# A change to a kernel

A Trainium2 kernel in Tile. Each change is traced through the code before it is run; then its result is given, and at the end why.

## The inputs

From the reference program:

~~~python
D_MODEL = 1024
BATCH = 1
SEQ = 1024
DEPTH = 2
N_A_LAYERS = DEPTH // 2
N_B_LAYERS = DEPTH - N_A_LAYERS
MLA_HEADS = 8
QK_NOPE = 128
QK_ROPE = 64
V_HEAD = 128
Q_LORA = 512
KV_LORA = 256
ROPE_THETA = 10000.0
DIFF_HEADS = 8
DIFF_HEAD = 64
DIFF_V = 2 * DIFF_HEAD
LAMBDA_STD = 0.1
D_FF = ((8 * D_MODEL // 3 + 255) // 256) * 256
EPS = 1e-6
Q_BLOCK = 128
NEG_INF = -1e30
kernel_name = "yoco_mla_diffattn_alibi_swiglu"
_drawn_inputs = setup_inputs
def setup_inputs(seed: int = 0) -> dict:
    key = jax.random.key(seed)
    ks = jax.random.split(key, 32)
    def w(k, shape, fan_in):
        return jax.random.normal(k, shape, jnp.float32) * (fan_in ** -0.5)
    def gain(k, shape):
        return 1.0 + 0.02 * jax.random.normal(k, shape, jnp.float32)
    nA, nB = N_A_LAYERS, N_B_LAYERS
    return {
        "x": jax.random.normal(ks[0], (BATCH, SEQ, D_MODEL), jnp.float32),
        "positions": jnp.broadcast_to(jnp.arange(SEQ, dtype=jnp.int32)[None, :], (BATCH, SEQ)),
        "attn_norm": gain(ks[1], (DEPTH, D_MODEL)),
        "ffn_norm": gain(ks[2], (DEPTH, D_MODEL)),
        "final_norm": gain(ks[3], (D_MODEL,)),
        "mla_w_dq": w(ks[4], (nA, D_MODEL, Q_LORA), D_MODEL),
        "mla_q_norm": gain(ks[5], (nA, Q_LORA)),
        "mla_w_uq": w(ks[6], (nA, Q_LORA, MLA_HEADS * (QK_NOPE + QK_ROPE)), Q_LORA),
        "mla_w_dkv": w(ks[7], (nA, D_MODEL, KV_LORA + QK_ROPE), D_MODEL),
        "mla_kv_norm": gain(ks[8], (nA, KV_LORA)),
        "mla_w_ukv": w(ks[9], (nA, KV_LORA, MLA_HEADS * (QK_NOPE + V_HEAD)), KV_LORA),
        "mla_w_o": w(ks[10], (nA, MLA_HEADS * V_HEAD, D_MODEL), MLA_HEADS * V_HEAD),
        "diff_kv_norm": gain(ks[11], (D_MODEL,)),
        "diff_w_k": w(ks[12], (D_MODEL, DIFF_HEADS * 2 * DIFF_HEAD), D_MODEL),
        "diff_w_v": w(ks[13], (D_MODEL, DIFF_HEADS * DIFF_V), D_MODEL),
        "diff_w_q": w(ks[14], (nB, D_MODEL, DIFF_HEADS * 2 * DIFF_HEAD), D_MODEL),
        "diff_lambda_q1": LAMBDA_STD * jax.random.normal(ks[15], (nB, DIFF_HEAD), jnp.float32),
        "diff_lambda_k1": LAMBDA_STD * jax.random.normal(ks[16], (nB, DIFF_HEAD), jnp.float32),
        "diff_lambda_q2": LAMBDA_STD * jax.random.normal(ks[17], (nB, DIFF_HEAD), jnp.float32),
        "diff_lambda_k2": LAMBDA_STD * jax.random.normal(ks[18], (nB, DIFF_HEAD), jnp.float32),
        "diff_subln": gain(ks[19], (nB, DIFF_V)),
        "diff_w_o": w(ks[20], (nB, DIFF_HEADS * DIFF_V, D_MODEL), DIFF_HEADS * DIFF_V),
        "ffn_w_gate_up": w(ks[21], (DEPTH, D_MODEL, 2 * D_FF), D_MODEL),
        "ffn_w_down": w(ks[22], (DEPTH, D_FF, D_MODEL), D_FF),
    }
def setup_inputs(seed=0):
    import zlib
    import numpy as np
    out = dict(_drawn_inputs(seed))
    spreads = {}
    factors = {'attn_norm': 4.331,
     'final_norm': 8.993,
     'mla_q_norm': 8.0,
     'mla_kv_norm': 8.0,
     'diff_kv_norm': 3.66,
     'diff_lambda_k2': 3.642,
     'diff_subln': 39.089,
     'ffn_norm': 8.0,
     'diff_lambda_q1': 3.07,
     'diff_lambda_k1': 4.261}
    for name, (base, spread) in spreads.items():
        noise = np.random.default_rng([zlib.crc32(name.encode()), seed]).standard_normal(out[name].shape)
        drawn = base * np.exp(spread * noise) if base else spread * noise
        out[name] = __import__('jax').numpy.asarray(drawn.astype(out[name].dtype))
    for name, factor in factors.items():
        out[name] = (out[name] * factor).astype(out[name].dtype)
    return out
~~~

## The kernel

This version passes the check below. Parts that the changes do not touch are left out, as marked.

~~~python
# ... lines 1 to 4 stand in the diff
from concourse import mybir
from concourse.masks import make_identity
from concourse._compat import with_exitstack
F32 = mybir.dt.float32
F32R = mybir.dt.float32r
I32 = mybir.dt.int32
AF = mybir.ActivationFunctionType
ALU = mybir.AluOpType
AX = mybir.AxisListType
PSUM = bass.MemoryType.PSUM
DRAM = bass.MemoryType.DRAM
P = 128
D = 1024
S = 1024
HF = 512
KT = D // P
HEADS = 8
# ... lines 22 to 25 left out
NQ = Q_LORA // P
NC_ = KV_LORA // P
ROPE_THETA = 10000.0
D_FF = 2816
NJ = D_FF // P
# ... lines 31 to 38 left out
def _parts(value, bits, n):
    out = []
    for _ in range(n):
        m, e = np.frexp(value)
        part = float(np.ldexp(np.trunc(np.ldexp(m, bits)), int(e) - bits))
# ... lines 44 to 46 left out
def _two_pi_parts():
# ... lines 48 to 50 left out
    for _ in range(8):
        unit = Fraction(2) ** grid
        part = (rest // unit) * unit
# ... lines 54 to 58 left out
def trunk(ctx: ExitStack, tc: tile.TileContext, A: dict, dbg: dict | None = None):
    nc = tc.nc
    dbg = dbg or {}
    def pool(name, bufs=1, stack=ctx, **kw):
        return stack.enter_context(tc.tile_pool(name=name, bufs=bufs, **kw))
    const = pool("const")
    dram = pool("dram", space=DRAM)
    mm = pool("mm", 3, space=PSUM)
    ident = const.tile([P, P], F32, name="ident")
# ... lines 68 to 73 left out
    def gain(which, k):
        c = GAINS[which] + k
        return gains[:, c : c + 1]
    rt = dict(reuse_waits="tile")
    o_hi = dram.tile([HEADS, P, S], F32R, name="o_hi")
    o_lo = dram.tile([HEADS, P, S], F32R, name="o_lo")
    h_spill = dram.tile([2, KT, P, HF], F32, name="h_spill")
    def bank(name="ps"):
        return mm.tile([P, HF], F32, name=name, tag="mm")
    def f32(ap):
        return ap.bitcast(F32)
    def move(dst, src):
        nc.sync.dma_start(out=f32(dst), in_=f32(src))
    def split(dst_hi, dst_lo, src, scale=1.0, sub=None):
        nc.scalar.activation(dst_hi, src, AF.Copy, scale=scale)
        if isinstance(scale, float) and scale == 1.0:
            (sub or nc.vector).tensor_tensor(dst_lo, src, f32(dst_hi), ALU.subtract)
        else:
            nc.vector.scalar_tensor_tensor(dst_lo, src, scale, f32(dst_hi), ALU.mult, ALU.subtract)
    def mm3(ps, parts):
        n = len(parts)
        for i, (lh, ll, rh, rl) in enumerate(parts):
# ... lines 96 to 99 left out
    def rsqrt(v, w):
        y, z, t = (small.tile([P, w], F32, name=n, tag=f"{n}{w}") for n in ("rsy", "rsz", "rst"))
        nc.vector.tensor_scalar(y.bitcast(I32), v.bitcast(I32), -0.5, 1597463007.0, ALU.mult, ALU.add)
        nc.vector.tensor_tensor(z, y, y, ALU.mult)
        nc.vector.tensor_tensor(z, z, v, ALU.mult)
        nc.vector.tensor_scalar(t, z, 0.375, -1.25, ALU.mult, ALU.add)
        nc.vector.tensor_tensor(t, t, z, ALU.mult)
        nc.vector.scalar_tensor_tensor(y, t, 1.875, y, ALU.add, ALU.mult)
        nc.vector.tensor_tensor(z, y, y, ALU.mult)
        nc.vector.tensor_tensor(z, z, v, ALU.mult)
        nc.vector.tensor_scalar(z, z, -0.5, 1.5, ALU.mult, ALU.add)
        nc.vector.tensor_tensor(y, y, z, ALU.mult)
        return y
    def mm3_steps(ps, parts, every):
        n = len(parts)
        for i, (lh, ll, rh, rl) in enumerate(parts):
            nc.tensor.matmul(ps, lhsT=lh, rhs=rh, start=i == 0, stop=False)
            nc.tensor.matmul(ps, lhsT=lh, rhs=rl, start=False, stop=False)
            nc.tensor.matmul(ps, lhsT=ll, rhs=rh, start=False, stop=i == n - 1)
            if (i + 1) % every == 0 and i + 1 < n:
                yield
    class Norm:
# ... lines 122 to 139 stand in the diff
                nc.tensor.matmul(ps[:, 64 * j : 64 * j + 64], lhsT=self.ss[:, j * P : (j + 1) * P], rhs=ones, start=True, stop=True)
# ... lines 141 to 154 stand in the diff
    l0 = ExitStack()
    keep = pool("keep", stack=l0)
    cqh = [[keep.tile([P, HF], F32R, name=f"cqh{k}{f}") for f in range(2)] for k in range(NQ)]
    cql = [[keep.tile([P, HF], F32R, name=f"cql{k}{f}") for f in range(2)] for k in range(NQ)]
    ckh = [[keep.tile([P, HF], F32R, name=f"ckh{k}{f}") for f in range(2)] for k in range(NC_)]
    ckl = [[keep.tile([P, HF], F32R, name=f"ckl{k}{f}") for f in range(2)] for k in range(NC_)]
    with tc.using_default_side("right"):
        late = pool("late", stack=l0)
# ... lines 163 to 167 left out
    right = ExitStack()
    with tc.using_default_side("right"):
        tmpa = pool("tmpa", 5, stack=right)
        tabs = pool("tabs", stack=right)
        wa_p = pool("wa", stack=right)
        xs = pool("xs", 8, stack=right)
    mm2 = pool("mm2a", 5, stack=right, space=PSUM)
    def trig_tables():
        w = S // 4
        c4 = tabs.tile([P, S], F32, name="c4")
        s4 = tabs.tile([P, S], F32, name="s4")
# ... lines 179 to 233 left out
    NA = 7
# ... lines 235 to 240 left out
    for k in range(KT):
        xt[k] = load_x(0, k)
        raw = wa_p.tile([P, NA * P], F32, name="war", tag="war", bufs=3)
# ... lines 244 to 253 left out
    for f in range(2):
        tok = slice(f * HF, (f + 1) * HF)
        acc = [mm2.tile([P, HF], F32, name="acc", tag="mm2") for _ in range(5)] + [bank() for _ in range(2)]
        norm = Norm(tmpa, D, adder=nc.gpsimd)
        for k in range(KT):
            if (f, k) == (0, 2):
                c4, s4, cs = trig_tables()
# ... lines 261 to 266 left out
            for n in range(NA):
                cols = slice(n * P, (n + 1) * P)
# ... lines 269 to 274 left out
        for which, dim, lo_n, n_t, dst_h, dst_l in (("q", Q_LORA, 0, NQ, cqh, cql), ("kv", KV_LORA, NQ, NC_, ckh, ckl)):
            norm = Norm(tmpa, dim, fast=f == 1)
# ... lines 277 to 297 left out
    for g in range(2):
        ws = []
        for i in range(2):
            raw = wa_p.tile([P, NQ * P], F32, name="wrr", tag="war", bufs=3)
# ... lines 302 to 310 left out
                ps = mm2.tile([P, HF], F32, name="psr", tag="mm2")
# ... lines 312 to 343 left out
    PAIRW = 2 * P
    wp = pool("w0", 2, stack=l0, **rt)
    qk = pool("qk0", 2, stack=l0, **rt)
    vp = pool("v0", 16, stack=l0, **rt)
    att = pool("att0", 2, stack=l0, **rt)
    scp = pool("sc0", 2, stack=l0, space=PSUM, **rt)
    tpp = pool("tp0", 1, stack=l0, space=PSUM, **rt)
    class Transposed:
        def __init__(self, pool_):
            self.pool, self.hi, self.lo = pool_, {}, {}
        def take(self, p, qt):
            qs = slice((qt % 2) * P, (qt % 2 + 1) * P)
            for g in range(0, qt + 1, 4):
                n = min(4, qt + 1 - g)
                if g not in self.hi:
                    self.hi[g] = self.pool.tile([P, 4, PAIRW], F32R, name="pth", tag="pth", bufs=3)
                    self.lo[g] = self.pool.tile([P, 4, PAIRW], F32R, name="ptl", tag="ptl", bufs=3)
# ... lines 361 to 365 left out
        def values(self, ps, vh, vl, c):
            last = 2 * c + 1
# ... lines 368 to 376 left out
    def weight(src, width, pool_):
        raw = pool_.tile([P, width], F32, name="wraw", tag=f"wraw{width}")
# ... lines 379 to 383 left out
    heads = {}
    def project0(h):
        st = heads.setdefault(h, {})
        def prep():
            st["wq"] = weight(A["wuqn"][h], NQ * P, wp)
            st["wk"] = weight(A["wuk"][h], NC_ * P, wp)
            for nm in ("q", "k"):
                for part in ("h", "l"):
                    st[nm + part] = qk.tile([P, S], F32R, name=nm + part, tag=nm + part)
            st["qr"] = qk.tile([P, S], F32R, name="qr", tag="qr")
            for part in range(4):
                move(st["qr"][part * 32 : (part + 1) * 32], qr_d[part, h])
        def proj(nm, f):
            tok = slice(f * HF, (f + 1) * HF)
            wh, wl = st["w" + nm]
            srch, srcl, n = (cqh, cql, NQ) if nm == "q" else (ckh, ckl, NC_)
            ps = bank("psp")
            yield from mm3_steps(ps, [(wh[:, k * P : (k + 1) * P], wl[:, k * P : (k + 1) * P], srch[k][f], srcl[k][f]) for k in range(n)], 2)
            split(st[nm + "h"][:, tok], st[nm + "l"][:, tok], ps)
# ... lines 403 to 421 left out
        st = heads[h]
        w = (qt + 1) * P
        q = slice(qt * P, (qt + 1) * P)
        ps = scp.tile([P, S], F32, name="sc", tag="sc")
# ... lines 426 to 442 left out
    def out0(h, c, tr):
        st, even = heads[h], heads[h - h % 2]
        ps = bank("pso")[:, :PAIRW]
# ... lines 446 to 450 left out
        cols = slice(c * PAIRW, (c + 1) * PAIRW)
        move(o_hi[h, :, cols], oh)
        move(o_lo[h, :, cols], ol)
    def attention(units, scores, out, project, att_pool, early, ahead, in_flight, score_us, chain_us, free_us, evac_us=1.6):
# ... lines 455 to 479 left out
        def fill():
# ... lines 481 to 487 left out
        scored, outs, trs, done = [], [], {}, set()
# ... lines 489 to 544 left out
        def do_out():
            nonlocal now
            o = outs[0]
            wait = next(o[3], "end")
# ... lines 549 to 553 left out
        with tc.manual_schedule(engines={mybir.EngineType.PE}):
            while True:
                can = [(f(), d) for f, d in ((can_score, do_score), (can_transpose, do_transpose), (can_out, do_out))]
                can = [(t, d) for t, d in can if t is not None]
# ... lines 558 to 560 left out
                elif budget:
                    fill()
                    now += 1.3
                elif can:
                    now = min(t for t, _ in can)
                else:
                    break
    units0 = [(h, qt) for h in range(HEADS) for qt in range(8)]
    attention(units0, scores0, out0, project0, att, 2, 3, 2, lambda qt: 0.27 * (qt + 1),
              lambda qt: 1.6 + 0.45 * (qt + 1), lambda qt: 0.9 + 0.28 * (qt + 1))
    l0.close()
    tail = ExitStack()
    xa = pool("xa", stack=tail, **rt)
# ... lines 574 to 581 stand in the diff
        def __init__(self, where, **names):
            self.where, self.names, self.turn = where, names, {}
        def tile(self, shape, dtype, name, tag, bufs=None):
            places = self.names[tag]
# ... lines 586 to 592 stand in the diff
        hp = pool(f"h{layer}", stack=body, **rt)
        z2 = pool(f"z2{layer}", stack=body, **rt)
        mm2 = pool(f"mmf{layer}", stack=body, space=PSUM, **rt)
        def zpool(place):
            return z1 if int(place[1:]) < 10 else z2
        tags = Tags(zpool, ss=("z10", "z11"), t=("z12", "z13"), r=("z9",), res=("z0", "z1", "z2", "z3"),
                    st=("z4", "z5", "z6", "z7"), s1=("z0", "z1", "z2"))
        def htile(n, f, name="h"):
            return hp.tile([P, HF], F32, name=name, tag=f"h{n}{f}")
        def xtile(i, s):
            where = xa if in_xa(i, s) else xb
# ... lines 604 to 610 stand in the diff
            return t
        def acc_a():
            return mm2.tile([P, HF], F32, name="pa", tag="pa", bufs=3)
        def acc_c():
            return mm2.tile([P, HF], F32, name="pc", tag="pc", bufs=2)
        h = [[None] * KT for _ in range(2)]
        x = [[None] * 4 for _ in range(7)]
        norms = []
        for f in range(2):
            tok = slice(f * HF, (f + 1) * HF)
            ot = []
            for k in range(KT):
                a, b = xtile(5 * f + k // 4, k % 4)
                move(a, o_h[k, :, tok])
                move(b, o_l[k, :, tok])
                ot.append((a, b))
            norm = Norm(tags, D, fast=f == 1)
            for n in range(KT):
                ws = []
                for i in range(2):
                    r = raw(A[f"wo{layer}"][n, :, i * HF : (i + 1) * HF])
                    w = wtile()
                    split(*w, r)
                    ws.append(w)
                res = tags.tile([P, HF], F32, "res", "res")
                nc.sync.dma_start(out=res, in_=resid[f, n])
                ps = acc_a()
                mm3(ps, [(*(t[:, (k % 4) * P : (k % 4 + 1) * P] for t in ws[k // 4]), *ot[k]) for k in range(KT)])
                t = h[f][n] = htile(n, f)
                nc.vector.tensor_tensor(t, ps, res, ALU.add)
                nc.sync.dma_start(out=h_mid[f, n], in_=t)
                norm.add(t)
            norms.append(norm)
            if f == 0:
                r = norm.finish()
                for k in range(KT):
                    t = h[0][k]
                    nc.vector.scalar_tensor_tensor(t, t, gain(f"ffn{layer}", k), r, ALU.mult, ALU.mult)
# ... lines 649 to 658 stand in the diff
                return self.b[i]
            def sub(self, dst, a, b):
                w = self.np * P
                nc.gpsimd.tensor_tensor(dst[:, :w], a[:, :w], b[:, :w], ALU.subtract)
# ... lines 663 to 673 stand in the diff
                    elif j == 4:
                        src = self.sub(b(1), b(3), b(1))
                    elif j == 6:
# ... lines 677 to 685 stand in the diff
            wh, wl = cols.get(i)
            n = len(xs[i])
            for k, (xh, xl) in enumerate(xs[i]):
                c = slice(k * P, (k + 1) * P)
                nc.tensor.matmul(ps, lhsT=wh[:, c], rhs=xh, start=start and k == 0, stop=False, skip_group_check=not start)
                nc.tensor.matmul(ps, lhsT=wh[:, c], rhs=xl, start=False, stop=False, skip_group_check=not start)
                nc.tensor.matmul(ps, lhsT=wl[:, c], rhs=xh, start=False, stop=k == n - 1, skip_group_check=not start)
        def up(j):
            cols = Columns([A["wgu"][layer, j, :, b] for b in range(4)], 4)
            m = j % 2
            s1 = tags.tile([P, HF], F32, "s1", "s1") if j < 3 else htile(4 + m, 1, "s1")
            a = acc_a()
            product(a, 0, cols, x)
            nc.scalar.activation(s1, a, AF.Copy)
            yield
            b = bank("pb")
            product(b, 1, cols, x)
# ... lines 703 to 706 left out
            s2 = htile(m, 0, "s2")
            nc.scalar.activation(s2, a, AF.Copy)
            yield
            c = acc_c()
            product(c, 3, cols, x)
            s5 = htile(4 + m, 0, "s5")
            nc.scalar.activation(s5, c, AF.Copy)
            yield
            product(a, 4, cols, x, start=False)
            nc.vector.tensor_tensor(s5, s5, a, ALU.add)
            yield
            product(c, 5, cols, x, start=False)
            nc.vector.tensor_tensor(s2, s2, c, ALU.add)
            nc.vector.tensor_tensor(s2, s2, s1, ALU.mult)
            nc.sync.dma_start(out=act_d[j, 0], in_=s2)
            yield
            product(a, 6, cols, x, start=False)
            sg = htile(m, 1, "sg")
            nc.scalar.activation(sg, a, AF.Silu)
# ... lines 726 to 742 stand in the diff
            yield
            b = bank("pb")
            product(b, 1, cols, xs)
            add(h11, b)
            yield
            product(a, 2, cols, xs, start=False)
            add(h12, a)
            yield
            c = acc_c()
            product(c, 3, cols, xs)
            add(h22, c)
            yield
            product(a, 4, cols, xs, start=False)
            add(h22, a)
            yield
            product(c, 5, cols, xs, start=False)
            add(h12, c)
            yield
# ... lines 761 to 782 stand in the diff
            xs[i].append(t)
        r = norms[1].finish()
        ups = [up(j) for j in range(NJ)]
        for j in range(2):
            next(ups[j]), next(ups[j])
        for k in range(4):
            a21, a22 = h[1][k], h[1][k + 4]
            for t, kk in ((a21, k), (a22, k + 4)):
# ... lines 791 to 835 stand in the diff
            nc.sync.dma_start(out=A["dbg"][h], in_=f32(o_hi[h]))
        return
    dist_d = dram.tile([HEADS, P, S], F32, name="dist_d")
    lam = const.tile([P, 1], F32, name="lam")
    subg = const.tile([P, 1], F32, name="subg")
    def positions_and_lambda(z):
# ... lines 842 to 844 left out
        posq = const.tile([P, KT], I32, name="posq")
        nc.sync.dma_start(out=posq, in_=A["posq"])
        qhf, qlf = (const.tile([P, KT], F32, name="q" + part) for part in ("hi", "lo"))
        parts(posq, KT, (qhf, qlf))
        for c in range(2):
            posk = z.tile([P, HF], I32, name="posk", tag="z0")
            nc.sync.dma_start(out=posk, in_=A["positions"][0:1, c * HF : (c + 1) * HF].partition_broadcast(P))
            khf = z.tile([P, HF], F32, name="khi", tag="z1")
            klf = z.tile([P, HF], F32, name="klo", tag="z2")
            parts(posk, HF, (khf, klf))
            for qt in range(4 * c, 8):
# ... lines 856 to 858 left out
                nc.vector.tensor_scalar(dn[:, :w], khf[:, :w], qhf[:, qt : qt + 1], 65536.0, ALU.subtract, ALU.mult)
                nc.vector.tensor_scalar(d2[:, :w], klf[:, :w], qlf[:, qt : qt + 1], None, ALU.subtract)
                nc.vector.tensor_tensor(dn[:, :w], dn[:, :w], d2[:, :w], ALU.add)
                if qt // 4 == c:
                    nc.gpsimd.affine_select(
                        out=dn[:, w - P : w], in_=dn[:, w - P : w], pattern=[[-1, P]], base=0, channel_multiplier=1,
                        compare_op=ALU.is_ge, fill=NEG,
# ... lines 866 to 868 left out
        nc.sync.dma_start(out=lv[:, : 4 * 64], in_=A["lams"].partition_broadcast(P))
        ls, le = (const.tile([P, 2], F32, name=n) for n in ("ls", "le"))
        for i in range(2):
            pr = lv[:, 256 + 64 * i : 320 + 64 * i]
            nc.vector.tensor_tensor(pr, lv[:, 128 * i : 128 * i + 64], lv[:, 128 * i + 64 : 128 * i + 128], ALU.mult)
            nc.vector.tensor_reduce(ls[:, i : i + 1], pr, AX.X, ALU.add)
        nc.scalar.activation(le, ls, AF.Exp)
# ... lines 876 to 906 stand in the diff
        c = GAINS[which] + k0
        m = n // 2
        out = []
        for i in range(2):
            raw = z1.tile([P, HF], F32, name="wr", tag=f"z{i}")
            nc.sync.dma_start(out=raw, in_=src[:, i * HF : (i + 1) * HF])
            wh = z1.tile([P, HF], F32R, name="wh", tag=f"z{2 + 2 * t + i}")
            wl = z1.tile([P, HF], F32R, name="wl", tag=f"z{6 + 2 * t + i}")
            r3 = raw.rearrange("p (k c) -> p k c", k=m)
            g = gains[:, c + i * m : c + (i + 1) * m].unsqueeze(2).to_broadcast([P, m, width])
            nc.gpsimd.tensor_tensor(r3, r3, g, ALU.mult)
# ... lines 918 to 949 stand in the diff
                qa = qk.tile([P, HF], F32R, name="qa", tag="qs", bufs=12)
                qb = qk.tile([P, HF], F32R, name="qb", tag="qs", bufs=12)
                nc.scalar.activation(qa[a], ps[a], AF.Copy, scale=qscale)
                nc.vector.scalar_tensor_tensor(qb[a], ps[a], qscale, f32(qa[a]), ALU.mult, ALU.subtract)
# ... lines 954 to 959 stand in the diff
        def vproj(kt):
            f, c = kt // 4, slice((kt % 4) * P, (kt % 4 + 1) * P)
            ps = bank("psv")[:, :PAIRW]
            yield from mm3_steps(ps, [(hn1[f][k][0][:, c], hn1[f][k][1][:, c],
                                       *(t[:, (k % 2) * PAIRW : (k % 2 + 1) * PAIRW] for t in st["wv"][k // 2])) for k in range(KT)], 4)
            vh = vp.tile([P, PAIRW], F32R, name="vh", tag="vh")
            vl = vp.tile([P, PAIRW], F32R, name="vl", tag="vl")
# ... lines 967 to 975 stand in the diff
    def scores1(h, qt):
        st = heads[h]
        w = (qt + 1) * P
        slope = 2.0 ** -(h + 1)
        dn = att.tile([P, S], F32, name="dn", tag="dn")
        nc.sync.dma_start(out=dn[:, :w], in_=dist_d[qt, :, :w])
        q = slice((qt % 4) * P, (qt % 4 + 1) * P)
        pr = []
        for j in range(2):
            qa, qb = st["q"][j, qt // 4]
            ps = scp.tile([P, S], F32, name="sc", tag="sc")
# ... lines 987 to 1002 left out
    def out1(h, c, tr):
        st, even = heads[h], heads[h - h % 2]
        ps = bank("pso")[:, :PAIRW]
# ... lines 1006 to 1010 left out
        done = st.setdefault("chunks", set())
# ... lines 1012 to 1015 left out
        cols = slice(f * HF, (f + 1) * HF)
        o = st["o"][:, cols]
        norm = Norm(att, 2 * 64)
        norm.add(o)
        yield 2.5
        r = norm.finish()
        nc.vector.scalar_tensor_tensor(o, o, subg[:, 0:1], r, ALU.mult, ALU.mult)
        oh = att.tile([P, HF], F32R, name="oh", tag="os")
        ol = att.tile([P, HF], F32R, name="ol", tag="os")
        split(oh, ol, o, sub=nc.gpsimd)
        move(o_hi[h, :, cols], oh)
        move(o_lo[h, :, cols], ol)
    def order1(h):
        return range(8) if h % 2 == 0 or h == HEADS - 1 else range(7, -1, -1)
    attention([(h, qt) for h in range(HEADS) for qt in order1(h)], scores1, out1, project1, att, 2, 2, 1,
              lambda qt: 0.22 * (qt + 1), lambda qt: 4.6 + 1.0 * (qt + 1), lambda qt: 1.2 + 0.42 * (qt + 1))
    l1.close()
    if dbg.get("stop") == "att1":
# ... lines 1034 to 1045 stand in the diff
    k, cols = w.shape
    return w.reshape(k // P, P, cols // n, n).transpose(2, 1, 0, 3).reshape(cols // n, P, k // P * n)
def layout(inputs):
    i = {k: np.asarray(v) for k, v in inputs.items()}
    c = np.ascontiguousarray
    out = {}
    out["x"] = c(i["x"][0].T.reshape(KT, P, 2, HF).transpose(2, 0, 1, 3))
    out["positions"] = c(i["positions"])
    out["posq"] = c(i["positions"].reshape(KT, P).T)
    col = lambda g: g.reshape(-1, P).T
    out["gains"] = c(np.concatenate([
# ... lines 1057 to 1083 left out
def kernel(**inputs):
# ... lines 1085 to 1088 left out
    A = {n: nc.dram_tensor(n, a.shape, mybir.dt.from_np(a.dtype), kind="ExternalInput").ap() for n, a in arrays.items()}
    A["out"] = nc.dram_tensor("out", (2, KT, P, HF), F32, kind="ExternalOutput").ap()
# ... lines 1091 to 1095 left out
~~~

## The check

Each version is built for the chip and then run in the instruction-level simulator with its race detector on. The run must end, and the outputs must be finite and agree with the reference within bounds. A version can fail by a data race, a semaphore race, a deadlock, NaN or inf, wrong values, a read of memory that it has not written, or a refusal by the build. The simulator fills memory that was never written with NaN and refuses most reads of bytes that still belong to an earlier tile. Tile gives a tile its slot at its first write; tiles of one tag take their slots in the order in which the code first writes them, while other ready work may be reordered; a deadlock over slots is found when the kernel is built.

## Change 1, to the kernel above

~~~diff
--- before.py
+++ after.py
@@ -1,4 +1,5 @@
 from contextlib import ExitStack
+from itertools import chain
 import numpy as np
 import concourse.bass as bass
 import concourse.tile as tile
@@ -122,18 +123,19 @@
         def __init__(self, tmp, dim, fast=False, adder=None, tag="t"):
             self.tmp, self.dim, self.fast, self.ss, self.tag = tmp, dim, fast, None, tag
             self.adder = adder or nc.vector
-        def add(self, src):
+        def add(self, src, adder=None):
             if self.ss is None:
                 self.ss = self.tmp.tile([P, HF], F32, name="ss", tag="ss", bufs=2)
                 nc.scalar.activation(self.ss, src, AF.Square)
             else:
                 sq = self.tmp.tile([P, HF], F32, name="sq", tag=self.tag)
                 nc.scalar.activation(sq, src, AF.Square)
-                self.adder.tensor_tensor(self.ss, self.ss, sq, ALU.add)
+                (adder or self.adder).tensor_tensor(self.ss, self.ss, sq, ALU.add)
         def finish(self, ahead=100):
             with tc.high_priority(offset=ahead):
-                return self._finish()
-        def _finish(self):
+                self.invert()
+                return self.spread()
+        def invert(self):
             n = HF // P
             ps = bank("psn")
             for j in range(n):
@@ -141,14 +143,16 @@
             v = small.tile([P, n], F32, name="ms", tag="ms")
             sums = ps.rearrange("p (j c) -> p j c", c=64)[:, :n, 0]
             nc.vector.tensor_scalar(v, sums, 1.0 / self.dim, EPS, ALU.mult, ALU.add)
-            y = rsqrt(v, n)
+            self.y = rsqrt(v, n)
+        def spread(self):
+            n = HF // P
             if self.fast:
                 r = bank("psr")
                 for j in range(n):
-                    nc.tensor.matmul(r[:, j * P : (j + 1) * P], lhsT=y[:, j : j + 1].to_broadcast([P, P]), rhs=ident, start=True, stop=True)
+                    nc.tensor.matmul(r[:, j * P : (j + 1) * P], lhsT=self.y[:, j : j + 1].to_broadcast([P, P]), rhs=ident, start=True, stop=True)
                 return r
             rd = dram.tile([n, P], F32, name="rd")
-            nc.sync.dma_start(out=rd.rearrange("j p -> p j"), in_=y)
+            nc.sync.dma_start(out=rd.rearrange("j p -> p j"), in_=self.y)
             r = self.tmp.tile([P, HF], F32, name="rms", tag="r", bufs=2)
             nc.sync.dma_start(out=r, in_=rd.rearrange("(o j) p -> o (j p)", o=1).partition_broadcast(P))
             return r
@@ -574,8 +578,8 @@
     z1 = pool("z1", stack=tail, **rt)
     act_d = dram.tile([NJ, 2, P, HF], F32, name="act_d")
     h_mid = dram.tile([2, KT, P, HF], F32, name="h_mid")
-    GROUPS = ((0, 1, 2), (3, 4, 5), (6, 7, 8), (9, 10))
-    SLOTS = (0, 1, 2, 3, 0, 1, 2, 3, 0, 1, 0)
+    GROUPS = ((0, 1), (2, 3, 4), (5, 6, 7), (8, 9, 10))
+    SLOTS = (0, 1, 2, 3, 0, 1, 2, 3, 0, 1, 2)
     def in_xa(i, s):
         return s >= 2 or i == 0
     class Tags:
@@ -586,7 +590,7 @@
             i = self.turn[tag] = self.turn.get(tag, -1) + 1
             place = places[i % len(places)]
             return self.where(place).tile(shape, dtype, name=name, tag=place)
-    def block_tail(layer, o_h, o_l, resid, last, side_work=None):
+    def block_tail(layer, o_h, o_l, resid, last, side_work=None, ahead=None, meanwhile=None):
         body = ExitStack()
         xb = pool(f"xb{layer}", stack=body, **rt)
         wp = pool(f"wf{layer}", 8, stack=body, **rt)
@@ -604,7 +608,7 @@
             return [where.tile([P, HF], F32R, name=f"x{part}", tag=f"x{i}{s}{part}") for part in "hl"]
         def wtile():
             return [wp.tile([P, HF], F32R, name="w" + part, tag="w" + part, bufs=8) for part in "hl"]
-        def raw(src, np_=4):
+        def raw(src=None, np_=4):
             t = wp.tile([P, HF], F32, name="wr", tag="wr", bufs=7)
             if src is not None:
                 nc.sync.dma_start(out=t[:, : np_ * P], in_=src)
@@ -649,10 +653,9 @@
                     x[k // 4][k % 4] = xtile(k // 4, k % 4)
                     split(*x[k // 4][k % 4], t)
         class Columns:
-            MADE = (0, 1, 3, 2, 4, 5, 6)
-            def __init__(self, srcs, np_):
-                self.srcs, self.np, self.made, self.forms = srcs, np_, 0, [None] * 7
-                self.b = [None] * 4
+            def __init__(self, srcs, np_, order=(0, 1, 3, 2, 4, 5, 6), kept=()):
+                self.srcs, self.np, self.order, self.kept = srcs, np_, iter(order), kept
+                self.forms, self.b = [None] * 7, [None] * 4
             def block(self, i):
                 if self.b[i] is None:
                     self.b[i] = raw(self.srcs[i], self.np)
@@ -663,11 +666,10 @@
                 return dst
             def get(self, i):
                 while self.forms[i] is None:
-                    j = self.MADE[self.made]
-                    self.made += 1
+                    j = next(self.order)
                     b = self.block
                     if j == 3:
-                        self.t = raw(None)
+                        self.t = raw()
                         src = self.sub(self.t, b(1), b(0))
                     elif j == 2:
                         src = self.sub(self.t, b(3), self.t)
@@ -677,9 +679,9 @@
                         src = self.sub(self.t, b(2), self.t)
                     else:
                         src = b({0: 0, 1: 2, 5: 3}[j])
-                    w = slice(0, self.np * P)
-                    hi, lo = wtile()
-                    split(hi[:, w], lo[:, w], src[:, w])
+                    w = self.np * P
+                    hi, lo = (t[:, :w] for t in (self.kept[j]() if j in self.kept else wtile()))
+                    split(hi, lo, src[:, :w])
                     self.forms[j] = hi, lo
                 return self.forms[i]
         def product(ps, i, cols, xs, start=True):
@@ -726,17 +728,19 @@
             nc.vector.tensor_tensor(s5, s5, sg, ALU.mult)
             nc.sync.dma_start(out=act_d[j, 1], in_=s5)
             yield
+        def wd(g, n, *how):
+            p0, np_ = GROUPS[g][0], len(GROUPS[g])
+            return Columns([A["wd"][layer, n, :, b, p0 : p0 + np_, :].rearrange("p k c -> p (k c)") for b in range(4)], np_, *how)
+        def add(t, ps):
+            nc.vector.tensor_tensor(t, t, ps, ALU.add)
         def down(g, n, xs):
-            p0, np_ = GROUPS[g][0], len(GROUPS[g])
-            cols = Columns([A["wd"][layer, n, :, b, p0 : p0 + np_, :].rearrange("p k c -> p (k c)") for b in range(4)], np_)
+            cols = wd(g, n)
             if g == 0:
                 for f in range(2):
                     for m in (n, n + 4):
                         h[f][m] = htile(m, f)
                         nc.sync.dma_start(out=h[f][m], in_=h_mid[f, m])
             h11, h12, h21, h22 = h[0][n], h[0][n + 4], h[1][n], h[1][n + 4]
-            def add(t, ps):
-                nc.vector.tensor_tensor(t, t, ps, ALU.add)
             a = acc_a()
             product(a, 0, cols, xs)
             add(h11, a)
@@ -761,22 +765,102 @@
             product(a, 6, cols, xs, start=False)
             add(h21, a)
             yield
+        def down_last(g, xs):
+            norms = [Norm(tags, D, fast=True) for _ in range(2)]
+            kept = []
+            for n in range(4):
+                own = {i: lambda i=i: xtile(2 * n + i // 6, 3) for i in (4, 6)} if n < 3 else ()
+                cols = wd(g, n, (3, 0, 5, 2, 1, 4, 6), own)
+                kept.append(cols)
+                h11, h12, h21, h22 = h[0][n], h[0][n + 4], h[1][n], h[1][n + 4]
+                c = acc_c()
+                product(c, 3, cols, xs)
+                add(h22, c)
+                a = acc_a()
+                product(a, 0, cols, xs)
+                add(h11, a)
+                product(c, 5, cols, xs, start=False)
+                add(h12, c)
+                product(a, 2, cols, xs, start=False)
+                add(h12, a)
+                norms[0].add(h12, nc.gpsimd)
+                add(h21, a)
+                add(h22, a)
+                b = bank("pb")
+                product(b, 1, cols, xs)
+                add(h11, b)
+                norms[0].add(h11, nc.gpsimd if n < 3 else None)
+                cols.get(6)
+            banks = {}
+            def second(n, i):
+                if i == 4:
+                    banks[n] = acc_a()
+                product(banks[n], i, kept[n], xs, start=i == 4)
+            def done(n, i, adder=None):
+                t = h[1][n + 4 if i == 4 else n]
+                add(t, banks[n])
+                norms[1].add(t, adder)
+            with tc.manual_schedule(engines={mybir.EngineType.PE, mybir.EngineType.DVE}):
+                second(0, 4), second(1, 4)
+                norms[0].invert()
+                done(0, 4, nc.gpsimd)
+                done(1, 4, nc.gpsimd)
+                second(2, 4), second(0, 6)
+                done(2, 4, nc.gpsimd)
+                first = last(0, h[0], norms[0].spread(), raw)
+                second(1, 6)
+                done(0, 6, nc.gpsimd)
+                next(first)
+                second(3, 4)
+                done(1, 6, nc.gpsimd)
+                next(first)
+                second(2, 6)
+                done(3, 4, nc.gpsimd)
+                next(first)
+                second(3, 6)
+                done(2, 6, nc.gpsimd)
+                next(first)
+                done(3, 6)
+                next(first)
+                fill = meanwhile() if meanwhile is not None else iter(())
+                next(fill, None), next(fill, None)
+                next(first)
+                norms[1].invert()
+                next(fill, None), next(fill, None)
+                next(first)
+                r = norms[1].spread()
+                for _ in chain(first, fill):
+                    pass
+            for _ in last(1, h[1], r, raw):
+                pass
         def sums(a11, a12, a21, a22, s1, s2, s4, eng):
             eng[0].tensor_tensor(s1, a21, a22, ALU.add)
+            yield
             eng[0].tensor_tensor(s2, s1, a11, ALU.subtract)
+            yield
             eng[1].tensor_tensor(a21, a11, a21, ALU.subtract)
+            yield
             eng[1].tensor_tensor(s4, a12, s2, ALU.subtract)
-            return [a11, a12, s2, s1, a21, s4, a22]
+            yield
         stage_sets = [[f"z{i}" for i in range(7)], [f"z{i}" for i in range(7, 14)]]
         staged = {}
-        def stage(p, places=None):
-            if places is None:
-                places = stage_sets[0]
-                stage_sets.reverse()
-            t = [(hp if q[0] == "h" else zpool(q)).tile([P, HF], F32, name="stg", tag=q) for q in places]
+        def stage(p):
+            stage_sets.reverse()
+            t = [zpool(q).tile([P, HF], F32, name="stg", tag=q) for q in stage_sets[0]]
             for i, (f, j) in enumerate(((0, 2 * p), (0, 2 * p + 1), (1, 2 * p), (1, 2 * p + 1))):
                 nc.sync.dma_start(out=t[i], in_=act_d[j, f])
-            staged[p] = sums(*t, (nc.gpsimd, nc.gpsimd))
+            a11, a12, a21, a22, s1, s2, s4 = t
+            staged[p] = [a11, a12, s2, s1, a21, s4, a22]
+            yield from sums(*t, (nc.gpsimd, nc.gpsimd))
+        def prepare(xs, free, pairs):
+            for p in free:
+                yield from stage(p)
+                for i in range(7):
+                    place(xs, p, i)
+                    if i % 2:
+                        yield
+            for p in pairs:
+                yield from stage(p)
         def place(xs, p, i, sub=None):
             t = xtile(i, SLOTS[p])
             split(*t, staged[p][i], sub=sub)
@@ -791,45 +875,44 @@
                 nc.vector.scalar_tensor_tensor(t, t, gain(f"ffn{layer}", kk), r, ALU.mult, ALU.mult)
             s1, s2 = (tags.tile([P, HF], F32, "st", "st") for _ in range(2))
             a11, a12 = h[0][k], h[0][k + 4]
-            forms = sums(a11, a12, a21, a22, s1, s2, a12, (nc.vector, nc.gpsimd))
+            forms = [a11, a12, s2, s1, a21, a12, a22]
+            for _ in sums(a11, a12, a21, a22, s1, s2, a12, (nc.vector, nc.gpsimd)):
+                pass
             for i in range(2, 7):
                 x[i][k] = xtile(i, k)
                 split(*x[i][k], forms[i], sub=nc.vector if i < 4 else nc.gpsimd)
         for j in range(NJ):
             if j == 6 and side_work is not None:
                 side_work(z1)
-            if j == NJ - 2:
-                stage(0), stage(1), stage(2, ("h20", "h60", "h21", "h61", "h30", "h70", "h31"))
+            if j == NJ - 8:
+                side = chain(*(stage(p) for p in GROUPS[0]))
             xs = [[] for _ in range(7)]
             done = 2 if j < 2 else 0
             for _ in ups[j]:
+                if j >= NJ - 8 and done % 2:
+                    next(side, None)
                 if j == NJ - 1:
                     for p in GROUPS[0]:
                         place(xs, p, done)
                 done += 1
-        norms = [Norm(tags, D, fast=True) for _ in range(2)]
-        for g in range(len(GROUPS)):
+        for g in range(len(GROUPS) - 1):
             after = [[] for _ in range(7)]
-            more = GROUPS[g + 1] if g + 1 < len(GROUPS) else ()
+            taken = [SLOTS[p] for p in GROUPS[g]]
+            free = [p for p in GROUPS[g + 1] if SLOTS[p] not in taken]
+            more = [p for p in GROUPS[g + 1] if p not in free]
+            side = prepare(after, free, more)
             for n in range(4):
-                if n == 1 and more:
-                    stage(more[0])
-                    for i in range(7):
-                        place(after, more[0], i, nc.gpsimd)
-                    for p in more[1:]:
-                        stage(p)
                 i = 0
                 for _ in down(g, n, xs):
+                    next(side, None)
                     if n == 3:
-                        for p in more[1:]:
+                        for p in more:
                             place(after, p, i)
                     i += 1
-                if not more:
-                    for f in range(2):
-                        for m in (n, n + 4):
-                            norms[f].add(h[f][m])
             xs = after
-        last(h, [norm.finish() for norm in norms])
+        if ahead is not None:
+            ahead()
+        down_last(len(GROUPS) - 1, xs)
         return body
     if dbg.get("stop") == "att0":
         for h in range(HEADS):
@@ -876,31 +959,6 @@
         nc.vector.tensor_tensor(lam, le[:, 0:1], le[:, 1:2], ALU.subtract)
         nc.vector.tensor_scalar(lam, lam, LAMBDA_INIT, None, ALU.add)
         nc.vector.tensor_scalar(subg, gain("sub", 0), 1.0 - LAMBDA_INIT, None, ALU.mult)
-    hn1 = [[None] * KT for _ in range(2)]
-    def last0(h, rs):
-        places = [(i, s) for i in range(7) for s in (2, 3)] + [(0, 0), (0, 1)]
-        for f in range(2):
-            for k in range(KT):
-                nc.sync.dma_start(out=h_spill[f, k], in_=h[f][k])
-        for f in range(2):
-            for k in range(KT):
-                t = z1.tile([P, HF], F32, name="hnt", tag=f"z{k % 4}")
-                nc.vector.tensor_tensor(t, h[f][k], rs[f], ALU.mult)
-                i, s = places[8 * f + k]
-                hn1[f][k] = [xa.tile([P, HF], F32R, name="a" + part, tag=f"x{i}{s}{part}") for part in "hl"]
-                split(*hn1[f][k], t, sub=nc.gpsimd if k % 2 else nc.vector)
-    block_tail(0, o_hi, o_lo, A["x"], last0, positions_and_lambda).close()
-    if dbg.get("stop") == "l0":
-        nc.sync.dma_start(out=A["dbg"], in_=h_spill.rearrange("f k p t -> k p f t"))
-        tail.close()
-        return
-    l1 = ExitStack()
-    qk = pool("qk1", 4, stack=l1, **rt)
-    vp = pool("v1", 10, stack=l1, **rt)
-    att = pool("att1", 2, stack=l1, **rt)
-    scp = pool("sc1", 2, stack=l1, space=PSUM, **rt)
-    tpp = pool("tp1", 1, stack=l1, space=PSUM, **rt)
-    heads.clear()
     turn1 = [0]
     def weight1(src, which, k0, n, width):
         t = turn1[0] = 1 - turn1[0]
@@ -918,32 +976,84 @@
             split(wh, wl, raw)
             out.append((wh, wl))
         return out
+    hn1 = [[None] * KT for _ in range(2)]
+    def project_weight(nm, h):
+        return weight1(A["wd" + nm][h], "kvd" if nm == "k" else "attn1", 0, KT, P)
+    first1 = {}
+    def ahead0():
+        for nm in "kq":
+            first1[nm] = project_weight(nm, 0)
+    def part(w, f, k):
+        return (*(t[:, (k % 4) * P : (k % 4 + 1) * P] for t in w[k // 4]), *hn1[f][k])
+    def both(f):
+        for nm in "kq":
+            first1[nm, f] = bank("psp")
+        for k in range(KT):
+            for nm in "kq":
+                lh, ll, rh, rl = part(first1[nm], f, k)
+                ps = first1[nm, f]
+                nc.tensor.matmul(ps, lhsT=lh, rhs=rh, start=k == 0, stop=False)
+                nc.tensor.matmul(ps, lhsT=lh, rhs=rl, start=False, stop=False)
+                nc.tensor.matmul(ps, lhsT=ll, rhs=rh, start=False, stop=k == KT - 1)
+            yield
+    def last0(f, h, r, tmp):
+        places = [(i, 2) for i in (0, 1, 2, 3, 5)] + [(0, 0), (0, 1), (6, 3)] + [(i, 3) for i in range(6)] + [(4, 2), (6, 2)]
+        waiting = []
+        def low():
+            k, hi, lo, t = waiting.pop()
+            (nc.gpsimd if f and k % 2 else nc.vector).tensor_tensor(lo, t, f32(hi), ALU.subtract)
+        for k in range(KT):
+            nc.sync.dma_start(out=h_spill[f, k], in_=h[k])
+            t = tmp()
+            nc.vector.tensor_tensor(t, h[k], r, ALU.mult)
+            i, s = places[8 * f + k]
+            hi, lo = hn1[f][k] = [xa.tile([P, HF], F32R, name="a" + part, tag=f"x{i}{s}{part}") for part in "hl"]
+            nc.scalar.activation(hi, t, AF.Copy)
+            if waiting:
+                low()
+            waiting.append((k, hi, lo, t))
+            yield
+        low()
+    block_tail(0, o_hi, o_lo, A["x"], last0, positions_and_lambda, ahead0, lambda: both(0)).close()
+    if dbg.get("stop") == "l0":
+        nc.sync.dma_start(out=A["dbg"], in_=h_spill.rearrange("f k p t -> k p f t"))
+        tail.close()
+        return
+    l1 = ExitStack()
+    qk = pool("qk1", 4, stack=l1, **rt)
+    vp = pool("v1", 10, stack=l1, **rt)
+    att = pool("att1", 2, stack=l1, **rt)
+    scp = pool("sc1", 2, stack=l1, space=PSUM, **rt)
+    tpp = pool("tp1", 1, stack=l1, space=PSUM, **rt)
+    heads.clear()
     def project1(h):
         st = heads.setdefault(h, {})
         slope = 2.0 ** -(h + 1)
         qscale = DIFF_SCALE / slope
         def prep(nm):
-            st["w" + nm] = weight1(A["wd" + nm][h], "kvd" if nm == "k" else "attn1", 0, KT, P)
+            st["w" + nm] = project_weight(nm, h) if h else first1[nm]
             if nm == "k":
                 st["k"] = [qk.tile([P, S], F32R, name="ks", tag="ks", bufs=4) for _ in range(2)]
             else:
                 st["q"] = {}
-        def accumulate(nm, f):
-            w = st["w" + nm]
+        def proj(nm, f):
             ps = bank("psp")
-            yield from mm3_steps(ps, [(*(t[:, (k % 4) * P : (k % 4 + 1) * P] for t in w[k // 4]), *hn1[f][k]) for k in range(KT)], 2)
-            return ps
-        def projk(f):
+            yield from mm3_steps(ps, [part(st["w" + nm], f, k) for k in range(KT)], 2)
+            use[nm](ps, f)
+        def both_use(f):
+            if f == 1:
+                yield from both(1)
+            for nm in "kq":
+                use[nm](first1[nm, f], f)
+        def usek(ps, f):
             tok = slice(f * HF, (f + 1) * HF)
-            ps = yield from accumulate("k", f)
             a, b = slice(0, 64), slice(64, 128)
             k1, k2 = st["k"]
             nc.scalar.activation(k1[a, tok], ps[a], AF.Copy)
             nc.scalar.activation(k2[b, tok], ps[b], AF.Copy)
             nc.vector.tensor_tensor(k1[b, tok], ps[a], f32(k1[a, tok]), ALU.subtract)
             nc.vector.tensor_tensor(k2[a, tok], ps[b], f32(k2[b, tok]), ALU.subtract)
-        def projq(f):
-            ps = yield from accumulate("q", f)
+        def useq(ps, f):
             for j in range(2):
                 a = slice(64 * j, 64 * j + 64)
                 o = slice(64 - 64 * j, 128 - 64 * j)
@@ -954,6 +1064,7 @@
                 move(qa[o], qa[a])
                 move(qb[o], qb[a])
                 st["q"][j, f] = (qa, qb)
+        use = {"k": usek, "q": useq}
         def vprep():
             st["wv"] = [w for i in range(2) for w in weight1(A["wdv"][h // 2, i], "kvd", 4 * i, 4, PAIRW)]
             st.setdefault("vh", {}), st.setdefault("vl", {})
@@ -967,9 +1078,12 @@
             split(vh, vl, ps)
             st["vh"][kt], st["vl"][kt] = vh, vl
         fs = (0, 1) if order1(h)[0] == 0 else (1, 0)
+        qk_tasks = [(0, lambda: prep("k"))] + [(4, lambda f=f: proj("k", f)) for f in range(2)]
+        qk_tasks += [(0, lambda: prep("q"))] + [(4, lambda f=f: proj("q", f)) for f in fs]
+        if h == 0:
+            qk_tasks = [(0, lambda: prep("k")), (0, lambda: prep("q")), (1, lambda: both_use(0)), (9, lambda: both_use(1))]
         return {
-            "qk": [(0, lambda: prep("k")), (4, lambda: projk(0)), (4, lambda: projk(1)), (0, lambda: prep("q"))]
-            + [(4, lambda f=f: projq(f)) for f in fs],
+            "qk": qk_tasks,
             "v0": [(0, vprep)] + [(2, lambda k=k: vproj(k)) for k in range(4)],
             "v1": [(2, lambda k=k: vproj(k)) for k in range(4, 8)],
         }
@@ -1034,12 +1148,11 @@
         for h in range(HEADS):
             nc.sync.dma_start(out=A["dbg"][h], in_=f32(o_hi[h]))
         return
-    def last1(h, rs):
+    def last1(f, h, r, tmp):
         for k in range(KT):
-            for f in range(2):
-                t = h[f][k]
-                nc.vector.scalar_tensor_tensor(t, t, gain("final", k), rs[f], ALU.mult, ALU.mult)
-                nc.sync.dma_start(out=A["out"][f, k], in_=t)
+            nc.vector.scalar_tensor_tensor(h[k], h[k], gain("final", k), r, ALU.mult, ALU.mult)
+            nc.sync.dma_start(out=A["out"][f, k], in_=h[k])
+            yield
     block_tail(1, o_hi, o_lo, h_spill, last1).close()
     tail.close()
 def _columns(w, n):
~~~

### Trace

1. Hunks in order.
   - Imports `chain`.
   - `Norm.add` gains `adder`. `finish` becomes `invert` (bank "psn", tag mm) plus `spread` (bank "psr", tag mm, if `fast`).
   - `GROUPS` and `SLOTS` are regrouped.
   - `block_tail` gains `ahead` and `meanwhile`; `raw()` gets a default.
   - `Columns` takes an order and `kept` tiles (tags x{i}3h/l in xa).
   - `down_last` replaces the last group's `down` and the joint `last`. It puts PE and DVE under `manual_schedule`.
   - `sums`, `stage` and `prepare` become generators; the staging loops move.
   - `weight1` moves up. `ahead0` fills z0 to z9 early. `both` holds two mm banks. `last0` and `last1` become generators per f.
   - `project1` uses `first1` for head 0.

2. Is the new product order still the same sum? The old `down` gave h11=P0+P1, h12=P0+P2+P3+P5, h22=P0+P2+P4+P3 and h21=P0+P2+P4+P6. In `down_last`, c=P3 goes to h22 and c=P3+P5 to h12. Bank a=P0 goes to h11, and a=P0+P2 goes to h12, h21 and h22. Then `banks[n]`=P4 goes to h22 and P4+P6 to h21. All four sums match.

3. Does the column order (3,0,5,2,1,4,6) read a block after it is overwritten? Form 3 makes t=b1-b0. Form 2 makes t=b3-t. Form 4 overwrites b1, whose only earlier reader is form 3. Form 6 uses b2 and t last. Forms 0, 5 and 1 read b0, b3 and b2, which nothing overwrites. Values hold, and five raws per n against 7 slots turn over because `cols.get(6)` finishes each n.

4. Are the kept tiles free? The last group is pairs 8, 9, 10, in slots 0, 1, 2. Slot 3 was pair 7, read only by group 2. For n=0, 1, 2 the tiles are (0,3),(1,3),(2,3),(3,3),(4,3),(5,3); n=3 uses `wtile`. The lambda reads n late, but is called inside its own iteration. `last0` with f=0 takes (0..3,2),(5,2),(0,0),(0,1),(6,3), whose products 0, 1, 2, 3, 5 are finished. With f=1 it takes (0..5,3),(4,2),(6,2), read last by `second(2,6)` and `second(3,6)`, both earlier in the code. No slot is reused too early here.

5. Do the staging generators run far enough? `stage` yields 4 times. For g=0, free=[2,3] and more=[4]: 2·(4+3)+4=18 yields against 21 calls before n=3. For g=1, free=[5] and more=[6,7]: 15. g=2 likewise gives 15. The first-group chain has 8 yields against three calls per j over j=14..21, which is 24. Every `staged[p]` is filled before `place`.

6. Does `ahead0` collide with the norm tiles? `weight1` first has t=1: wh in z4,z5 and wl in z8,z9. Then t=0: z2,z3 and z6,z7. Raws sit in z0,z1. The norms use ss in z10,z11 and t in z12,z13. Tag "r" (z9) is not used with `fast=True`. These are disjoint.

7. Are the pa banks enough? There are 3 slots, and n=0, 1, 2 hold them. `second(3,4)` needs the first back, and `done(0,6)`, which is the last read of `banks[0]`, stands before it. That closes.

8. Are the mm banks enough in the manual block? `mm = pool("mm", 3, space=PSUM)`, and every `bank(...)` uses `tag="mm"`. Layer 0 passes `lambda: both(0)` as `meanwhile`. By hand:
   - `norms[0].invert()` takes psn, read by its `tensor_scalar` and then free.
   - `norms[0].spread()` takes psr, since `fast=True` returns the bank `r`. Call it r0. `last0` reads it in `nc.vector.tensor_tensor(t, h[k], r, ALU.mult)` for k=0..7, one k per `next(first)`.
   - Calls to `next(first)` before `fill`: after `done(0,6)`, `done(1,6)`, `done(3,4)`, `done(2,6)` and `done(3,6)`. That is five, so k=0..4.
   - `next(fill)` twice: `both(0)` makes two "psp" banks and writes both with k=0 and k=1. The live mm banks are now r0, psp k and psp q, which is 3 of 3.
   - `next(first)`: k=5.
   - `norms[1].invert()`: `ps = bank("psn")`, a fourth mm tile.

9. Can any of the three be released before that psn is written? The psp banks get matmuls for k=2..7 from later `next(fill)` calls. Those are PE instructions after psn's matmuls in the manual order, and the banks are read by `usek`/`useq` only in layer 1's attention. So neither can free first. r0 is still to be read for k=6 (the `next(first)` after `invert`) and k=7 (in `chain(first, fill)`).

10. Could the DVE run those two multiplies ahead? The block is `tc.manual_schedule(engines={mybir.EngineType.PE, mybir.EngineType.DVE})`, so DVE is held to the written order. `invert` emits `nc.vector.tensor_scalar(v, sums, ...)` and then `rsqrt`'s vector operations, all before k=6's multiply. That `tensor_scalar` needs psn's matmuls. These need a free mm slot, which needs r0's release, which needs k=6 and k=7 on DVE, behind the `tensor_scalar`. The cycle closes: psn → r0 release → DVE k=7 → DVE `tensor_scalar` → psn.

11. Could the fourth tile find another bank? The bank total is mm 3 + pa 3 + pc 2 = 8, all that the Trainium skill gives per partition on its PSUM page, and a tag takes slots only from its own pool. Nothing printed gives mm a fourth slot. The earlier users of mm ("pb" of n=3, and the first psn) are already released, so they do not help beyond the three.

12. Does layer 1 share this? There `meanwhile` is None, so r0 and psn are two banks, then psr a third. Only layer 0 is caught.

13. Remaining places, briefly. `both(0)` reads `hn1[0][k]` at k=0,1 after five calls of `last0`; `low()` trails by one k, so lows 0..3 are written by then. `useq` and `usek` carry the old bodies. Head 0's weights come from `first1`, set in `ahead0` before any read.

14. Weighing: products, staging and slots all close. The mm tag needs four live banks against three, with PE and DVE both pinned in an order that puts the release after the need. This does not depend on timing. The forecast is that the build finds a slot deadlock in layer 0's `down_last`, before any value could be compared.

Verdict before the run: it deadlocks (chance of passing: 7 in 100).

### Result

The version deadlocked.

~~~text
DeadlockException: Deadlock detected!
Tile wr_11445 (needed by I-11446, InstDMACopy from kernel.py::970) is waiting for a slot of tag 'z0' of pool 'z1' (bufs=1); all of that tag's slots are held by wr_11431.
Tile wh_11433 (needed by I-11436, InstActivation from kernel.py::89) is waiting for a slot of tag 'z4' of pool 'z1' (bufs=1); all of that tag's slots are held by wh_10654.
Tile wr_11452 (needed by I-11453, InstDMACopy from kernel.py::970) is waiting for a slot of tag 'z1' of pool 'z1' (bufs=1); all of that tag's slots are held by wr_11438.
Tile wh_11440 (needed by I-11443, InstActivation from kernel.py::89) is waiting for a slot of tag 'z5' of pool 'z1' (bufs=1); all of that tag's slots are held by wh_10661.
Tile psn_11276 (needed by I-11277, InstMatmult from kernel.py::142) is waiting for a slot of tag 'mm' of pool 'mm' (bufs=3); all of that tag's slots are held by psp_11255, psp_11256, psr_11159.
If the tiles on a line above must be live at the same time, raise bufs= for their tag or give some of them another tag.
  line 1204, in kernel: with tile.TileContext(nc) as tc:
~~~

## Trying a fix

Steps 8 to 10 found it: psn_11276 is norms[1].invert()'s fourth bank; psr_11159 and psp_11255, psp_11256 hold mm's three. The z0, z1, z4, z5 waits likely follow. norms[1] needs banks elsewhere; tag pc has two idle after the last group, preserving the written interleaving.

~~~diff
--- before.py
+++ after.py
@@ -124,4 +124,5 @@
             self.tmp, self.dim, self.fast, self.ss, self.tag = tmp, dim, fast, None, tag
             self.adder = adder or nc.vector
+            self.psum = bank
         def add(self, src, adder=None):
             if self.ss is None:
@@ -138,5 +139,5 @@
         def invert(self):
             n = HF // P
-            ps = bank("psn")
+            ps = self.psum()
             for j in range(n):
                 nc.tensor.matmul(ps[:, 64 * j : 64 * j + 64], lhsT=self.ss[:, j * P : (j + 1) * P], rhs=ones, start=True, stop=True)
@@ -148,5 +149,5 @@
             n = HF // P
             if self.fast:
-                r = bank("psr")
+                r = self.psum()
                 for j in range(n):
                     nc.tensor.matmul(r[:, j * P : (j + 1) * P], lhsT=self.y[:, j : j + 1].to_broadcast([P, P]), rhs=ident, start=True, stop=True)
@@ -768,4 +769,5 @@
         def down_last(g, xs):
             norms = [Norm(tags, D, fast=True) for _ in range(2)]
+            norms[1].psum = acc_c
             kept = []
             for n in range(4):
~~~

Both pc banks are free once the loop's `add(h12, c)` has read them, so the second norm's sums and spread need no mm slot. The mm tag then holds the first norm's spread and two psp banks, exactly three, and PSUM's total is unchanged. Both pc tiles are last read inside block_tail, before its pool closes. The remaining risk is a second fault in the staging or in layer 1 that the build's stop concealed. Chance of passing: 77 in 100.

The patched version passed the check.

The run confirms that the patched version builds and agrees with the reference in the simulator; it was not run on a chip. The patch cures the fault: the second norm's psn and psr sit in pc, so mm needs three live tiles. The manual order, `both(0)` and the interleaving stay. Given up are pc's slots while those tiles live, in layer 1 too, where the move was not needed. The edits were not tested singly.

## Why change 1 failed

The rule comes from Tile's slots and the manual order: a tile waits for a slot of its own tag, so when all of that tag's slots are held, at least one must be freed by instructions that are not ordered behind the one that needs it. Before the change, the final norms finished together ahead of `last`, with no psp open, so at most two of their psr and psn tiles had to be live at once and three mm slots were enough.

On a chip. The build stops while the instructions are being ordered, so no program exists and nothing reaches a chip.

The trace in hindsight. The forecast was right. Steps 8 to 10 decided it, and the message names the holders they counted.

Step 4 is false in one place: it lists (6,3) among tiles "whose products 0, 1, 2, 3, 5 are finished". That tile belongs to form 6, whose product is not in that list; it is free because slot 3 served pair 7 in the group before, as the step's own earlier sentence says.

Step 1 says that `prepare` becomes a generator; the change adds it.

The counts in steps 8 and 11 hold on recounting: five `next(first)` before the fill, eight banks in all. The message's `bufs=3` bears out step 11, that nothing gives mm a fourth slot.

To carry over. When a change opens long-lived tiles inside a manually ordered block, count the live tiles of each tag at every new request. Where no slot is free, check that at least one is freed by instructions that are not ordered after the one that needs it.
